# A change to a kernel

A Trainium2 kernel in Tile. Each change is traced through the code before it is run; then its result is given, and at the end why.

## The inputs

From the reference program:

~~~python
D_MODEL = 1024
BATCH = 1
SEQ = 1024
DEPTH = 2
BLOCK = 128
A_HEADS = 8
A_HEAD_DIM = 64
A_WIDTH = A_HEADS * A_HEAD_DIM
DILATED = ((128, 1), (512, 4), (2048, 16))
B_WIDTH = D_MODEL - A_WIDTH
SCONV_WIDTH = 3
IN_SPLITS = (A_WIDTH, A_WIDTH, A_WIDTH, B_WIDTH, B_WIDTH, B_WIDTH)
IN_WIDTH = sum(IN_SPLITS)
RET_HEADS = 4
RET_KDIM = D_MODEL // RET_HEADS
RET_VDIM = 2 * D_MODEL // RET_HEADS
RET_CHUNK = 128
ROPE_BASE = 10000.0
D_FF = 2816
FFN_CONV_WIDTH = 3
EPS = 1e-6
N_EVEN = (DEPTH + 1) // 2
N_ODD = DEPTH // 2
kernel_name = "hybrid_dilated_shortconv_retention_trunk"
_drawn_inputs = setup_inputs
def setup_inputs(seed: int = 0) -> dict:
    key = jax.random.key(seed)
    ks = jax.random.split(key, 24)
    nrm = lambda k, shape, s: jax.random.normal(k, shape, jnp.float32) * s
    gain = lambda k, shape: 1.0 + 0.02 * jax.random.normal(k, shape, jnp.float32)
    D = D_MODEL
    return {
        "x": jax.random.normal(ks[0], (BATCH, SEQ, D), jnp.float32),
        "even_norm": gain(ks[1], (N_EVEN, D)),
        "even_w_in": nrm(ks[2], (N_EVEN, D, IN_WIDTH), D ** -0.5),
        "even_q_gain": gain(ks[3], (N_EVEN, A_HEAD_DIM)),
        "even_k_gain": gain(ks[4], (N_EVEN, A_HEAD_DIM)),
        "even_sconv_w": nrm(ks[5], (N_EVEN, SCONV_WIDTH, B_WIDTH), SCONV_WIDTH ** -0.5),
        "even_w_out": nrm(ks[6], (N_EVEN, A_WIDTH + B_WIDTH, D), (A_WIDTH + B_WIDTH) ** -0.5),
        "odd_norm": gain(ks[7], (N_ODD, D)),
        "ret_wq": nrm(ks[8], (N_ODD, D, RET_HEADS * RET_KDIM), D ** -0.5),
        "ret_wk": nrm(ks[9], (N_ODD, D, RET_HEADS * RET_KDIM), D ** -0.5),
        "ret_wv": nrm(ks[10], (N_ODD, D, RET_HEADS * RET_VDIM), D ** -0.5),
        "ret_wg": nrm(ks[11], (N_ODD, D, RET_HEADS * RET_VDIM), D ** -0.5),
        "ret_gn_gain": gain(ks[12], (N_ODD, RET_HEADS, RET_VDIM)),
        "ret_wo": nrm(ks[13], (N_ODD, RET_HEADS * RET_VDIM, D), (RET_HEADS * RET_VDIM) ** -0.5),
        "ffn_norm": gain(ks[14], (DEPTH, D)),
        "ffn_w_up": nrm(ks[15], (DEPTH, D, 2 * D_FF), D ** -0.5),
        "ffn_conv_w": nrm(ks[16], (DEPTH, FFN_CONV_WIDTH, 2 * D_FF), FFN_CONV_WIDTH ** -0.5),
        "ffn_w_down": nrm(ks[17], (DEPTH, D_FF, D), D_FF ** -0.5),
    }
def setup_inputs(seed=0):
    import zlib
    import numpy as np
    out = dict(_drawn_inputs(seed))
    spreads = {}
    factors = {'even_q_gain': 8.0,
     'even_k_gain': 8.0,
     'odd_norm': 3.258,
     'ret_gn_gain': 6.847,
     'ffn_norm': 2.822}
    for name, (base, spread) in spreads.items():
        noise = np.random.default_rng([zlib.crc32(name.encode()), seed]).standard_normal(out[name].shape)
        drawn = base * np.exp(spread * noise) if base else spread * noise
        out[name] = __import__('jax').numpy.asarray(drawn.astype(out[name].dtype))
    for name, factor in factors.items():
        out[name] = (out[name] * factor).astype(out[name].dtype)
    return out
~~~

## The kernel

This version passes the check below. Parts that the changes do not touch are left out, as marked.

~~~python
from itertools import chain
import numpy as np
import concourse.bass as bass
import concourse.tile as tile
from concourse import mybir
F32 = mybir.dt.float32
F32R = mybir.dt.float32r
AF = mybir.ActivationFunctionType
ALU = mybir.AluOpType
P = 128
T = 1024
D = 1024
NT = T // P
KT = D // P
HALF = 512
DFF = 2816
NFF = DFF // P
AH = 8
EPS = 1e-6
RAW = 3
HL = 6
FILL = 3
PLAN = "s0 q0 s1 q1 r0 t0 s2 q2 c0 r1 t1 s3 q3 c1 r2 t2 c2 r3 h3 t3 c3 h4"
PLAN_LATE = "t0 c0 s2 q2 t1 s3 q3 c1 r2 t2 c2 r3 t3 h3 c3 h4"
SFILL = ((1, 1, 2), (1, 0, 2))
OFILL = ((0, 1, 1, 0), (1, 1, 1, 0))
MIX = (0, 0, 0, 0, 3, 3, 2)
LAST_MIX = (0, 0, 0, 0, 3, 0, 0)
PAIRS = ((0, 2), (1, 3), (4, 6), (5, 7))
ORDER = tuple(t for p in PAIRS for t in p)
PASSES = ((0, 0), (0, 1), (1, 0))
def _constants():
    ident = np.eye(P, dtype=np.float32)
    delta = np.arange(P)[:, None] - (np.arange(T)[None, :] - (T - P))
    count = np.zeros((P, T), np.int64)
    for window, dil in ((128, 1), (512, 4), (2048, 16)):
        count += (delta >= 0) & (delta % dil == 0) & (delta // dil <= window // dil)
    mask = np.where(count > 0, np.log(np.maximum(count, 1)), -1e30).astype(np.float32)
    tri = np.ones((P, HALF), np.float32)
    tri[:, :P] = np.triu(np.ones((P, P), np.float32))
    half = 128
    inv = np.float32(10000.0) ** (-np.arange(half, dtype=np.float32) / np.float32(half))
    ang = (np.arange(T, dtype=np.float32)[:, None] * inv[None, :]).astype(np.float32).astype(np.float64)
    cos, sin = np.cos(ang).T, np.sin(ang).T
    rot = np.zeros((4, 2, P, 4, HALF), np.float32)
    t = np.arange(T, dtype=np.float64)
    for h in range(4):
        lg = np.log1p(-(2.0 ** (-5.0 - h)))
        dq, dk = np.exp(lg * (t - HALF)), np.exp(lg * (HALF - t)) / 16.0
        for i, tab in enumerate((cos * dq, sin * dq, cos * dk, sin * dk)):
            for s in range(2):
                rot[h, s, :, i, :] = tab[:, s * HALF : (s + 1) * HALF]
    return {"c_ident": ident, "c_mask": mask, "c_tri": tri, "c_rot": rot}
def trunk(tc, a):
    nc = tc.nc
    act, dve, pool, pe, sync = nc.scalar, nc.vector, nc.gpsimd, nc.tensor, nc.sync
    PSUM = bass.MemoryType.PSUM
    uid = [0]
    def nm(s):
        uid[0] += 1
        return f"{s}_{uid[0]}"
    class Pool:
        def __init__(self, name, side="left", space=None):
            kw = {} if space is None else {"space": space}
            self.cm = tc.tile_pool(name=nm(name), bufs=1, side=side, **kw)
            self.p = self.cm.__enter__()
        def tile(self, shape, tag, bufs=1, dt=F32):
            return self.p.tile(shape, dt, tag=tag, name=nm(tag), bufs=bufs)
        def close(self):
            self.cm.__exit__(None, None, None)
    def psum_pool(name):
        return Pool(name, space=PSUM)
    def f(ap):
        return ap.bitcast(F32)
    def split(hi, lo, src, eng=None):
        act.copy(hi, src)
        (eng or pool).tensor_tensor(lo, src, f(hi), ALU.subtract)
    cp = Pool("cp")
    wp = Pool("wp")
    xp = Pool("xp")
    sm = Pool("sm")
    ident = cp.tile([P, P], "ident")
    mhalf = cp.tile([P, 8], "mhalf")
    cols = cp.tile([P, 30], "cols")
    qgain = cp.tile([P, 1], "qgain")
    xb = xp.tile([P, NT, D], "xb")
    def load(src, n=512):
        raw = wp.tile([P, 512], "raw", RAW)
        sync.dma_start(out=raw if n == 512 else raw.rearrange("p (a n) -> p a n", n=n), in_=src)
        return raw
    def hilo(src, into=None, eng=None):
        hl = wp.tile([P, 2, 512], "hl", HL, F32R) if into is None else into
        split(hl[:, 0, :], hl[:, 1, :], src, eng)
        return hl
    def col_block(w, c0, half):
        return load(w[half * 512 : (half + 1) * 512, c0 : c0 + P].rearrange("(a p) n -> p a n", p=P), P)
    def row_block(w, r, c0):
        return load(w[r * P : (r + 1) * P, c0 : c0 + 512])
    def w_cols(w, c0):
        b = [hilo(col_block(w, c0, i)) for i in range(2)]
        return lambda s, k: b[k // 4][:, s, (k % 4) * P : (k % 4 + 1) * P]
    def w_rows(w, r):
        return [hilo(row_block(w, r, hf * 512)) for hf in range(2)]
    def rsqrt_mean(out, ss, n, width):
        pool.tensor_scalar(out, ss, 1.0 / n, EPS, ALU.mult, ALU.add)
        pool.tensor_tensor(out, out, mhalf[:, :width], ALU.pow)
    def row_gains(g, parts):
        for i, t in enumerate(parts):
            sync.dma_start(out=t, in_=g[0:1, i * HALF : (i + 1) * HALF].to_broadcast([P, HALF]))
        return parts
    def inverse_rms(xt, junk):
        ss = sm.tile([P, 1], "ss", 4)
        act.activation(junk, xt, AF.Square, accum_out=ss)
        r = sm.tile([P, 1], "rr", 8)
        rsqrt_mean(r, ss, D, 1)
        return r
    def normed(xt, r, g, xn):
        for i in range(2):
            cs = slice(i * HALF, (i + 1) * HALF)
            dve.scalar_tensor_tensor(xn[:, cs], xt[:, cs], r, g[i], ALU.mult, ALU.mult)
        return xn
    def turn(xn, h, bank):
        pt = bank()
        for k in range(4):
            pe.transpose(pt[:, k * P : (k + 1) * P], xn[:, (4 * h + k) * P : (4 * h + k + 1) * P], ident)
        return pt.rearrange("p (k t) -> p k t", k=4)
    def combine(n, pts, xc, t12, t34):
        ts = slice(n * P, (n + 1) * P)
        b11, b12, b21, b22 = pts
        t1, t2, t3, t4 = (
            t[:, i * HALF : (i + 1) * HALF].rearrange("p (k t) -> p k t", k=4) for t in (t12, t34) for i in range(2)
        )
        def put(b, src, eng):
            split(xc[b][:, 0, :, ts], xc[b][:, 1, :, ts], src, eng)
        act.copy(t4, b12)
        dve.tensor_tensor(t1, t4, b11, ALU.subtract)
        put(0, b11, dve)
        dve.tensor_tensor(t3, b22, t4, ALU.subtract)
        dve.tensor_tensor(t2, b22, t1, ALU.subtract)
        put(2, b22, dve)
        dve.tensor_tensor(t4, t2, b21, ALU.subtract)
        put(1, b21, dve)
        for b, t in ((3, t1), (5, t3), (4, t2), (6, t4)):
            put(b, t, pool)
    def strassen(w, c1, c2, xc, fp, banks, out, spare=None):
        np_ = len(banks)
        width = HALF // np_
        helper = pool if np_ == 1 else dve
        def product(u, hl, b, first=True):
            for k in range(4):
                for i, (ws, xs) in enumerate(PASSES):
                    pe.matmul(
                        u, hl[:, ws, k * P : (k + 1) * P], xc[b][:, xs, k, cols_],
                        start=(first and k == 0 and i == 0), stop=(k == 3 and i == 2), skip_group_check=True,
                    )
        def half(u, i):
            return u.rearrange("p (a b t) -> p a b t", a=2, b=2)[:, ps_ : ps_ + 2 // np_, i, :]
        def v(u):
            return u.rearrange("p (a t) -> p a t", t=256)
        def s_tile():
            return fp.tile([P, 512], "s", 3)
        hl = {}
        def weights(name, src, into=None):
            if name not in hl:
                hl[name] = hilo(src, into, helper)
        for n, bank in enumerate(banks):
            cols_, ps_ = slice(n * width, (n + 1) * width), n
            if n == 0:
                a11 = col_block(w, c1, 0)
                weights(11, a11)
                a21, a22 = col_block(w, c2, 0), col_block(w, c2, 1)
                s1, s2, s3 = s_tile(), s_tile(), s_tile()
                dve.tensor_tensor(s1, a21, a22, ALU.add)
                dve.tensor_tensor(s2, s1, a11, ALU.subtract)
                helper.tensor_tensor(s3, a11, a21, ALU.subtract)
                a12 = col_block(w, c1, 1)
                weights(12, a12)
                u1, u2 = fp.tile([P, T], "u", 4), fp.tile([P, T], "u", 4)
            x, y, wb, z = (bank()[:, :width] for _ in range(4))
            product(x, hl[11], 0)
            act.copy(half(u1, 0), v(x))
            if n == 0:
                weights(22, a22)
            yield
            product(y, hl[12], 1)
            dve.tensor_tensor(half(u1, 0), half(u1, 0), v(y), ALU.add)
            if n == 0:
                weights("s2", s2)
            yield
            product(wb, hl[22], 6)
            if n == 0:
                weights("s1", s1)
                s4 = s_tile()
                helper.tensor_tensor(s4, a12, s2, ALU.subtract)
            yield
            product(x, hl["s2"], 4, False)
            act.copy(half(u1, 1), v(x))
            if n == 0:
                weights("s3", s3)
            yield
            product(z, hl["s1"], 3)
            act.copy(half(u2, 1), v(z))
            if n == 0:
                weights("s4", s4, spare() if spare else None)
            yield
            product(x, hl["s3"], 5, False)
            dve.tensor_tensor(half(u2, 1), half(u2, 1), v(x), ALU.add)
            act.copy(half(u2, 0), v(x))
            dve.tensor_tensor(half(u2, 0), half(u2, 0), v(wb), ALU.subtract)
            yield
            product(z, hl["s4"], 2, False)
            dve.tensor_tensor(half(u1, 1), half(u1, 1), v(z), ALU.add)
            if n == np_ - 1:
                out += [u1, u2]
            yield
    def sweep(lhs, ws, tiles, bank, after=None):
        n = len(ws)
        for t in tiles:
            for hf in range(2):
                o = bank()
                for j in range(n):
                    for i, (ls, w) in enumerate(PASSES):
                        pe.matmul(
                            o, lhs[j](ls, t), ws[j][hf][:, w, :],
                            start=(j == 0 and i == 0), stop=(j == n - 1 and i == 2),
                        )
                xs = xb[:, t, hf * 512 : (hf + 1) * 512]
                dve.tensor_tensor(xs, xs, o, ALU.add)
            if after:
                after(t)
            yield
    def run(gen):
        for _ in gen:
            pass
    xtp = Pool("xtp")
    xT = xtp.tile([P, 2, KT, T], "xT", dt=F32R)
    vp = Pool("vp")
    vf = vp.tile([P, NT, HALF], "vf")
    np_ = Pool("nrm", "right")
    w_in = a["even_w_in"][0]
    def load_x(t):
        sync.dma_start(out=xb[:, t, :], in_=a["x"][0, t * P : (t + 1) * P, :])
    load_x(0)
    sync.dma_start(out=ident, in_=a["c_ident"])
    g0 = row_gains(a["even_norm"][0:1], [np_.tile([P, HALF], f"g{i}") for i in range(2)])
    load_x(1)
    r0 = np_.tile([P, P], "r0")
# ... lines 248 to 259 left out
    def sconv(k, j):
        return cols[:, 4 * k + j : 4 * k + j + 1]
    def gncol(h, j):
        return cols[:, 12 + 4 * h + j : 13 + 4 * h + j]
    ps = psum_pool("ps1")
    def n_bank():
        return ps.tile([P, 512], "n", 4)
    def n_rows(t):
        xn = np_.tile([P, D], "xn", 2)
        return normed(xb[:, t, :], inverse_rms(xb[:, t, :], xn), g0, xn)
    xn = n_rows(0)
    for t in range(NT):
        pts = [turn(xn, h, n_bank) for h in range(2)]
# ... lines 273 to 282 left out
    dve.tensor_scalar(qgain, cols[:, 28:29], cols[:, 29:30], 0.125, ALU.mult, ALU.mult)
    def natural(w, c0, half, banks):
        for k in range(KT):
            hl = early.pop(0) if early else hilo(row_block(w, k, c0))
            for t in range(4):
                t0 = (half * 4 + t) * P
                for i, (xs, ws) in enumerate(PASSES):
                    pe.matmul(
                        banks[t], xT[:, xs, k, t0 : t0 + P], hl[:, ws, :],
                        start=(k == 0 and i == 0), stop=(k == KT - 1 and i == 2),
                    )
    flip = [0]
    def four_banks():
        flip[0] ^= 1
        return [ps.tile([P, 512], "nu"[flip[0]], 4) for _ in range(4)]
    xq = xb.rearrange("p (c two) d -> p c two d", two=2)
    for isk in (1, 0):
        for half in range(2):
            banks = four_banks()
            natural(w_in, 512 * isk, half, banks)
            for t in range(4):
                tt = half * 4 + t
                sq = np_.tile([P, 512], "sq", 2)
                act.activation(sq, banks[t], AF.Square)
                ss = np_.tile([P, AH], "ss8", 4)
                dve.tensor_reduce(ss, sq.rearrange("p (h d) -> p h d", h=AH), mybir.AxisListType.X, ALU.add)
                r = np_.tile([P, AH], "rr8", 4)
# ... lines 310 to 317 left out
        banks = four_banks()
# ... lines 319 to 325 left out
    msk = tp.tile([P, T], "msk")
    sync.dma_start(out=msk, in_=a["c_mask"])
    def halves(w, c0):
        hl = w_cols(w, c0)
        for hf in range(2):
            u = ps.tile([P, 512], "u", 2)
            for k in range(KT):
                for i, (ws, xs) in enumerate(PASSES):
                    pe.matmul(
                        u, hl(ws, k), xT[:, xs, k, hf * 512 : (hf + 1) * 512],
                        start=(k == 0 and i == 0), stop=(k == KT - 1 and i == 2),
                    )
                yield None
            yield slice(hf * 512, (hf + 1) * 512), u
    def gated_conv(c):
        z = tp.tile([P, T], "z")
# ... lines 342 to 357 left out
    def softmax(qk, head, qb):
        h0 = head * 64
        probs = []
        for i in (2 * qb, 2 * qb + 1):
            nk = (i + 1) * P
            pr_ = tp.tile([P, T], "p", 4)
            mx = None
            for k0 in range(0, nk, 512):
                n = min(512, nk - k0)
                sp = ps.tile([P, 512], "s", 3)
# ... lines 368 to 372 left out
                m2 = tp.tile([P, 1], "mx", 8)
# ... lines 374 to 378 left out
            ng = tp.tile([P, 1], "ng", 4)
            dve.tensor_scalar(ng, mx, -1.0, None, ALU.mult)
            dn = tp.tile([P, 1], "dn", 4)
            act.activation(pr_[:, :nk], pr_[:, :nk], AF.Exp, bias=ng, accum_out=dn)
            rd = tp.tile([P, 1], "rd", 4)
# ... lines 384 to 387 left out
    def weigh(probs, vh, st, head, qb, fill):
        h0 = head * 64
        pv = ps.tile([P, 256], "pv")
        def product(ph, blocks):
            for kb, col, n in blocks:
                for s in range(2):
                    pe.matmul(
                        pv[:, 256 - n :], vh[:, kb, head].rearrange("p s d -> p (s d)"),
                        ph[:, s, col : col + n], start=(kb == 0 and s == 0), stop=(kb == 2 * qb + 1 and s == 1),
                    )
        held = None
        for kg in range(qb + 1):
            pt = ps.tile([P, 512], "pt", 2)
# ... lines 401 to 407 left out
            ph = tp.tile([P, 2, 512], "ph", 2, dt=F32R)
# ... lines 409 to 416 left out
        tmp = tp.tile([64, 256], "pvt", 2)
        act.copy(tmp, pv[64:128, :])
        dve.tensor_tensor(st[h0 : h0 + 64, qb * 256 : (qb + 1) * 256], pv[0:64, :], tmp, ALU.add)
    def heads(pr, fill):
        qk = tp.tile([P, 2, 2, T], "qk", dt=F32R)
        for half in range(2):
            for s in (1, 0):
                pt = ps.tile([P, 512], "pt", 2)
# ... lines 425 to 436 left out
    def values(pr):
        vh = tp.tile([P, NT, 2, 2, 64], "vh", dt=F32R)
        vs = vf[:, :, pr * P : (pr + 1) * P].rearrange("p t (h d) -> p t h d", h=2)
        act.copy(vh[:, :, :, 0, :], vs)
        dve.tensor_tensor(vh[:, :, :, 1, :], vs, f(vh[:, :, :, 0, :]), ALU.subtract)
        return vh
    w_out = a["even_w_out"][0]
    mix = {}
    def gather(js, into, src=None):
        for j in js:
            hl = into.tile([P, 2, T], "h" if j == 6 else f"ab{j}", dt=F32R)
            split(hl[:, 0, :], hl[:, 1, :], xb[:, j, :] if src is None else src, dve if j in (1, 5, 0, 6) else None)
            mix[j] = hl
            if src is None:
                load_x(j)
    def project(js, tiles, bank, after=None):
        return sweep(
            [lambda s, t, h=mix[j]: h[:, s, t * P : (t + 1) * P] for j in js],
            [w_rows(w_out, (j // 2) + (4 if j % 2 else 0)) for j in js], tiles, bank, after,
        )
    def u_bank():
        return ps.tile([P, 512], "u", 2)
# ... lines 459 to 473 left out
    steps = filler()
    def fill(n):
        for _ in range(n):
            next(steps, None)
    units = [(pr, qb, head) for pr in range(4) for qb in range(4) for head in range(2)]
    st3 = tp.tile([P, T], "st3")
    at = {"heads": 1, "values": 1, "pairs": 0}
    qk, vh = heads(0, lambda n: None), values(0)
    held = softmax(qk, 0, 0)
    for n, (pr, qb, head) in enumerate(units):
        probs = held
        if n + 1 < len(units):
            pr2, qb2, head2 = units[n + 1]
            if pr2 != pr:
                qk = heads(pr2, fill)
                at["heads"] += 1
                if pr2 == 3:
                    load_x(6)
            held = softmax(qk, head2, qb2)
        fill(FILL)
        weigh(probs, vh, st3 if pr == 3 else xb[:, 2 * pr, :], head, qb, fill)
        if n + 1 < len(units) and pr2 != pr:
            vh = values(pr2)
            at["values"] += 1
            at["pairs"] += 1
    run(steps)
    mp = mix["mp"]
    gather((6,), mp, st3)
    tp.close()
    ps.close()
    ps = psum_pool("ps3")
    def o_bank():
        return ps.tile([P, 512], "o", 4)
    def b_bank():
        return ps.tile([P, 512], "b", 4)
    for js in ((0, 2), (4,)):
        run(project(js, ORDER, o_bank))
    mix["ab"].close()
    wk = Pool("wk")
    xcp = {}
    def open_xc():
        for b in (2, 5, 3, 4, 6, 1, 0):
            xcp[b] = Pool("xc", "right")
    def close_xc(*parts):
        for b in parts:
            xcp[b].close()
    def xc_tiles():
        return [xcp[b].tile([P, 2, 4, HALF], "xc", dt=F32R) for b in range(7)]
    open_xc()
    def u_tile():
        return mp.tile([P, T], "u", 4)
    def h_tile():
        return mp.tile([P, 2, T], "h", dt=F32R)
    class Norming:
        def __init__(self, g):
            self.g = row_gains(g, [wk.tile([P, HALF], "s", 3) for _ in range(2)])
            self.r, self.rows, self.pts = {}, {}, {}
        def play(self, plan, xc=None, sweep=None, head=None):
            for what, n in plan.split():
                n = int(n)
                if what in "sh":
                    for _ in range(2 if what == "s" else n):
                        next(sweep if what == "s" else head)
                elif what == "q":
                    self.r[n] = [
                        inverse_rms(xb[:, t, :], wk.tile([P, T], "s", 3, mybir.dt.bfloat16)) for t in PAIRS[n]
                    ]
                elif what == "r":
                    self.rows[n] = [normed(xb[:, t, :], r, self.g, u_tile()) for t, r in zip(PAIRS[n], self.r[n])]
                elif what == "t":
                    self.pts[n] = [turn(xn, h, b_bank) for h in range(2) for xn in self.rows[n]]
                else:
                    combine(n, self.pts[n], xc, u_tile(), u_tile())
    def first_block(w, c1, c2, xc):
        us = []
        def spare():
            return h_tile().rearrange("p s (a n) -> p (s a) n", a=2)[:, :2, :]
        return strassen(w, c1, c2, xc, Both, (o_bank, b_bank), us, spare), us
    class Both:
        @staticmethod
        def tile(shape, tag, bufs):
            return (mp if tag == "u" else wk).tile(shape, tag, bufs)
    xc = xc_tiles()
    nrm = Norming(a["ffn_norm"][0:1])
    head = first_block(a["ffn_w_up"][0], 0, NFF * P, xc)
    nrm.play(PLAN, xc, project((6,), ORDER, o_bank), head[0])
    def ffn(l, xc, head, tail):
        w_up, w_down = a["ffn_w_up"][l], a["ffn_w_down"][l]
        cc = wk.tile([P, 132], "cc")
        cw = a["ffn_conv_w"][l].rearrange("k (j c) -> k j c", c=P)
        def conv_columns():
            rows = u_tile()
            sync.dma_start(out=rows[:88, :P], in_=cw[0:2].rearrange("k j c -> (k j) c"))
            sync.dma_start(out=rows[:44, P : 2 * P], in_=cw[2])
            pc = o_bank()
            pe.transpose(pc[:, :88], rows[:88, :P], ident[:88, :88])
            pe.transpose(pc[:, 88:132], rows[:44, P : 2 * P], ident[:44, :44])
            dve.tensor_copy(cc, pc[:, :132])
        def wcol(k, j):
            return cc[:, 44 * k + j : 44 * k + j + 1]
        def conv(j, us, ranges):
            cs = u_tile(), u_tile()
            if len(ranges) == 1:
                h = h_tile()
                h = [h[:, :, :HALF], h[:, :, HALF:]]
            else:
                h = [wp.tile([P, 2, HALF], "hl", HL, F32R) for _ in ranges]
            for t0, t1 in ranges:
                for jj, u, c in ((NFF + j, us[1], cs[1]), (j, us[0], cs[0])):
                    act.mul(c[:, t0:t1], u[:, t0:t1], wcol(2, jj))
                    for d in (1, 2):
                        s0 = max(t0, d)
                        dve.scalar_tensor_tensor(
                            c[:, s0:t1], u[:, s0 - d : t1 - d], wcol(2 - d, jj), c[:, s0:t1], ALU.mult, ALU.add
                        )
                c = cs[0][:, t0:t1]
                act.activation(c, c, AF.Silu)
                dve.tensor_tensor(c, c, cs[1][:, t0:t1], ALU.mult)
                for i in range(t0, t1, HALF):
                    split(h[i // HALF][:, 0], h[i // HALF][:, 1], cs[0][:, i : i + HALF])
            return h
        def down(j, h, tiles, after=None):
            def lhs(s, t):
                return h[t // 4][:, s, t % 4 * P : (t % 4 + 1) * P]
            return sweep([lhs], [w_rows(w_down, j)], tiles, o_bank, after)
        d = iter(())
        for j in range(NFF):
            last = j == NFF - 1
            us = head[1] if j == 0 else []
            steps = head[0] if j == 0 else strassen(w_up, j * P, (NFF + j) * P, xc, Both, (b_bank,), us)
            for n, _ in enumerate(steps):
                for _ in range((MIX, LAST_MIX)[last][n]):
                    next(d, None)
            if j == 0:
                conv_columns()
            h = conv(j, us, ((0, HALF), (HALF, T)) if last else ((0, T),))
            run(d)
            if not last:
                d = down(j, h, range(NT))
        tail(lambda tiles, after=None: down(NFF - 1, h, tiles, after))
    nxt = {}
    def to_ret(down):
        nxt["xc"] = xc_tiles()
        nrm = Norming(a["odd_norm"][0:1])
        nxt["head"] = first_block(a["ret_wq"][0], 0, P, nxt["xc"])
        nrm.play(PLAN, nxt["xc"], down(ORDER), nxt["head"][0])
    ffn(0, xc, head, to_ret)
    dp = Pool("dp", space=bass.MemoryType.DRAM)
    scr = dp.tile([48, P, T], "scr")
    xc = nxt["xc"]
    pairs = []
    for h in range(4):
        for name, n in (("ret_wq", 2), ("ret_wk", 2), ("ret_wv", 4), ("ret_wg", 4)):
            pairs += [(a[name][0], (h * n + i) * P, name == "ret_wg") for i in range(0, n, 2)]
    def fetch(t, h, i, n, half):
        ts = slice(half * HALF, (half + 1) * HALF)
        sync.dma_start(out=t, in_=scr[h * 12 + i : h * 12 + i + n, :, ts].rearrange("a p t -> p a t"))
        return t
    def table(t, h, half, s):
        sync.dma_start(out=t, in_=a["c_rot"][h, half, :, 2 * s : 2 * s + 2, :])
        return t
    def pair_tile():
        return u_tile().rearrange("p (a t) -> p a t", a=2)
    def fetch_q(h, half):
        q = f(h_tile()).rearrange("p s (a t) -> p s a t", a=2)
        return table(q[:, 0], h, half, 0), fetch(q[:, 1], h, 0, 2, half)
    def fetch_k(h, half):
        return table(rt[0].tile([P, 2, HALF], "tab"), h, half, 1), fetch(pair_tile(), h, 2, 2, half)
    rt = {}
    wo = a["ret_wo"][0]
    def rotate(s, tab, raw):
        u0, u1, cs, sn = raw[:, 0, :], raw[:, 1, :], tab[:, 0, :], tab[:, 1, :]
        dst = rt[1].tile([P, 2, 2, HALF], f"qk{s}", dt=F32R)
        r = rt[0].tile([P, 2, HALF], "kf") if s else pair_tile()
        for i in range(2):
            t = wk.tile([P, HALF], "s", 3)
            dve.tensor_tensor(t, u1, (sn, cs)[i], ALU.mult)
            dve.tensor_tensor(r[:, i, :], u0, (cs, sn)[i], ALU.mult)
            (dve if i == s else pool).tensor_tensor(r[:, i, :], r[:, i, :], t, (ALU.subtract, ALU.add)[i])
        split(dst[:, 0], dst[:, 1], r, dve if s else pool)
        return dst, r
    def values_h(vt, bank=b_bank):
        v = rt[2].tile([P, 2, 4, HALF], "v", dt=F32R)
        for t in range(4):
            pt = bank()
            for c in range(4):
                pe.transpose(pt[:, c * P : (c + 1) * P], vt[:, c, t * P : (t + 1) * P], ident)
            act.copy(v[:, 0, t, :], pt)
            dve.tensor_tensor(v[:, 1, t, :], pt, f(v[:, 0, t, :]), ALU.subtract)
        return v
    SOFF = (0, 512, 896, 1152)
    def scores(q, k):
        sT = rt[3].tile([P, 2, 1280], "sT", dt=F32R)
        for j in range(4):
# ... lines 668 to 675 left out
            t = wk.tile([P, HALF], "s", 3)
# ... lines 677 to 679 left out
    def key_rows(kf):
        kn = rt[3].tile([P, 4, HALF], "ky", dt=F32R).rearrange("p t (s d) -> p t s d", s=2)
        for t in range(4):
            pt = b_bank()
            for d in range(2):
                pe.transpose(pt[:, d * P : (d + 1) * P], kf[:, d, t * P : (t + 1) * P], ident)
            act.copy(kn[:, t, 0, :], pt[:, :256])
            dve.tensor_tensor(kn[:, t, 1, :], pt[:, :256], f(kn[:, t, 0, :]), ALU.subtract)
        return kn
    def first_state(kn, v):
# ... lines 690 to 697 left out
        st = rt[3].tile([P, 2, 2, HALF], "st", dt=F32R)
# ... lines 699 to 702 left out
    def outputs(half, q, v, sT, st):
        y = f(rt[3].tile([P, 4, HALF], "ky", dt=F32R))
        for t in range(4):
# ... lines 706 to 714 left out
            bs, mv, r = rt[3].tile([P, 6], "bs", 2), rt[3].tile([P, 2], "mv", 2), sm.tile([P, 1], "rr", 8)
# ... lines 716 to 721 left out
    def gated(h, y, gt, last):
        yT = [yp.tile([P, 2, 2, HALF], "ya", dt=F32R)]
        yT.append(
            h_tile().rearrange("p s (c t) -> p s c t", c=2) if last else yp.tile([P, 2, 2, HALF], "yb", dt=F32R)
        )
        for c in range(4):
            pt = b_bank()
            for t in range(4):
                pe.transpose(pt[:, t * P : (t + 1) * P], y[:, t, c * P : (c + 1) * P], ident)
            dve.scalar_tensor_tensor(gt[:, c, :], pt, gncol(h, c), gt[:, c, :], ALU.mult, ALU.mult)
            d = yT[c // 2][:, :, c % 2]
            split(d[:, 0], d[:, 1], gt[:, c, :], (pool, dve)[c % 2])
        return yT
    def wo_sweep(half, h, yT, g, tiles, after=None):
        def lhs(j):
            return lambda s, t: yT[g][:, s, j, (t - 4 * half) * P : (t - 4 * half + 1) * P]
        return sweep(
            [lhs(j) for j in range(2)], [w_rows(wo, h * 4 + 2 * g + j) for j in range(2)], tiles, o_bank, after
        )
    def fetch_v(h, half):
        return fetch(rt[0].tile([P, 4, HALF], "vt"), h, 4, 4, half)
    def fetch_g(h, half):
        return fetch(rt[3].tile([P, 4, HALF], "gt"), h, 8, 4, half)
    unit0 = {}
    def last_block(steps):
        raw_q = fetch_q(0, 0)
        raw_k = fetch(pair_tile(), 0, 2, 2, 0)
        yield next(steps)
        close_xc(0)
        rt[0] = Pool("rt0")
        unit0["v"] = fetch_v(0, 0)
        unit0["tri"] = rt[0].tile([P, HALF], "tri")
        sync.dma_start(out=unit0["tri"], in_=a["c_tri"])
        yield next(steps)
        close_xc(1)
        rt[1] = Pool("rt1")
        unit0["q"] = rotate(0, *raw_q)
        unit0["k"] = rotate(1, table(rt[0].tile([P, 2, HALF], "tab"), 0, 0, 1), raw_k)
        yield next(steps)
        close_xc(6)
        rt[2] = Pool("rt2")
        unit0["vs"] = values_h(unit0["v"], o_bank)
        yield from steps
        close_xc(4, 3, 5, 2)
        rt[3] = Pool("rt3")
    for n, (w, c0, gate) in enumerate(pairs):
        us = [] if n else nxt["head"][1]
        steps = strassen(w, c0, c0 + P, xc, Both, (b_bank,), us) if n else nxt["head"][0]
        run(steps if n + 1 < len(pairs) else last_block(steps))
        for i, u in enumerate(us):
            if gate:
                act.activation(u, u, AF.Silu)
            act.dma_start(out=scr[2 * n + i], in_=u)
    yp = Pool("yp")
    units = [(h, half) for h in range(4) for half in range(2)]
    (q, _), (k, kf) = unit0["q"], unit0["k"]
    v, gt = unit0["vs"], fetch_g(0, 0)
    steps = iter(())
    for n, (h, half) in enumerate(units):
        more = n + 1 < len(units)
        sT = scores(q, k)
        fill(SFILL[half][0])
# ... lines 784 to 795 left out
        if more:
            run(steps)
        else:
            fill(2)
        yT = gated(h, y, gt, not more)
        if not more:
            run(steps)
            nrm = Norming(a["ffn_norm"][1:2])
            nrm.play("q0 r0 q1 r1")
        if more:
            gt = fetch_g(*units[n + 1])
            tiles = range(4 * half, 4 * half + 4)
            steps = chain(*[wo_sweep(half, h, yT, g, tiles) for g in range(2)])
    run(wo_sweep(half, h, yT, 0, ORDER[4:]))
    for p in (yp, rt[3], rt[2], rt[1], rt[0]):
        p.close()
    open_xc()
    xc = xc_tiles()
    head = first_block(a["ffn_w_up"][1], 0, NFF * P, xc)
    nrm.play(PLAN_LATE, xc, wo_sweep(half, h, yT, 1, ORDER[4:]), head[0])
    def to_out(down):
        run(down(range(NT), lambda t: sync.dma_start(out=a["out"][0, t * P : (t + 1) * P, :], in_=xb[:, t, :])))
    ffn(1, xc, head, to_out)
    close_xc(0, 1, 6, 4, 3, 5, 2)
    for p in (ps, dp, wk, mp, sm, xp, wp, cp):
        p.close()
_INS = [
    "x", "even_norm", "even_w_in", "even_q_gain", "even_k_gain", "even_sconv_w", "even_w_out",
    "odd_norm", "ret_wq", "ret_wk", "ret_wv", "ret_wg", "ret_gn_gain", "ret_wo",
    "ffn_norm", "ffn_w_up", "ffn_conv_w", "ffn_w_down",
]
def kernel(**inputs):
    import concourse.bacc as bacc
    from concourse.bass_utils import run_bass_kernel_spmd
    nc = bacc.Bacc("TRN2", target_bir_lowering=False, num_devices=1)
    arrays, aps = {}, {}
    for name, v in [(n, inputs[n]) for n in _INS] + list(_constants().items()):
        v = np.ascontiguousarray(v)
        arrays[f"in_{name}"] = v
        aps[name] = nc.dram_tensor(f"in_{name}", v.shape, mybir.dt.from_np(v.dtype), kind="ExternalInput").ap()
    aps["out"] = nc.dram_tensor("out_0", (1, T, D), F32, kind="ExternalOutput").ap()
    with tile.TileContext(nc) as tc:
        trunk(tc, aps)
    r = run_bass_kernel_spmd(nc, [arrays], core_ids=[0])
    return r.results[0]["out_0"]
~~~

## The check

Each version is built for the chip and then run in the instruction-level simulator with its race detector on. The run must end, and the outputs must be finite and agree with the reference within bounds. A version can fail by a data race, a semaphore race, a deadlock, NaN or inf, wrong values, a read of memory that it has not written, or a refusal by the build. The simulator fills memory that was never written with NaN and refuses most reads of bytes that still belong to an earlier tile. Tile gives a tile its slot at its first write; tiles of one tag take their slots in the order in which the code first writes them, while other ready work may be reordered; a deadlock over slots is found when the kernel is built.

## Change 1, to the kernel above

~~~diff
--- before.py
+++ after.py
@@ -17,17 +17,21 @@
 NFF = DFF // P
 AH = 8
 EPS = 1e-6
-RAW = 3
-HL = 6
+RAW = 5
+HL = 7
+KH = NFF // 2
+AHEAD = 3
 FILL = 3
-PLAN = "s0 q0 s1 q1 r0 t0 s2 q2 c0 r1 t1 s3 q3 c1 r2 t2 c2 r3 h3 t3 c3 h4"
-PLAN_LATE = "t0 c0 s2 q2 t1 s3 q3 c1 r2 t2 c2 r3 t3 h3 c3 h4"
+PLAN = "s0 q0 s1 q1 r0 t0 s2 q2 c0 r1 t1 s3 q3 c1 r2 t2 c2 r3 h4 t3 c3 h4"
+PLAN_LATE = "t0 c0 s2 q2 t1 s3 q3 c1 r2 t2 c2 r3 t3 h4 c3 h4"
+PLAN_DOWN = (
+    "a0 d2 a1 d2 a2 d2 a3 d5 A0 A1 b0 b1 B0 B1",
+    "d3 t0 c0 d3 t1 c1 d3 h1 d2 b2 A2 B2 b3 h1 t2 c2 h2 A3 B3 t3 c3 h4",
+)
 SFILL = ((1, 1, 2), (1, 0, 2))
 OFILL = ((0, 1, 1, 0), (1, 1, 1, 0))
-MIX = (0, 0, 0, 0, 3, 3, 2)
-LAST_MIX = (0, 0, 0, 0, 3, 0, 0)
-PAIRS = ((0, 2), (1, 3), (4, 6), (5, 7))
-ORDER = tuple(t for p in PAIRS for t in p)
+PAIRS = (((0, 2), (1, 3), (4, 6), (5, 7)), ((0, 4), (1, 5), (2, 6), (3, 7)))
+ORDER = tuple(t for p in PAIRS[0] for t in p)
 PASSES = ((0, 0), (0, 1), (1, 0))
 def _constants():
     ident = np.eye(P, dtype=np.float32)
@@ -62,6 +66,8 @@
     class Pool:
         def __init__(self, name, side="left", space=None):
             kw = {} if space is None else {"space": space}
+            if space is None:
+                kw["reuse_waits"] = "tile"
             self.cm = tc.tile_pool(name=nm(name), bufs=1, side=side, **kw)
             self.p = self.cm.__enter__()
         def tile(self, shape, tag, bufs=1, dt=F32):
@@ -142,7 +148,7 @@
         put(1, b21, dve)
         for b, t in ((3, t1), (5, t3), (4, t2), (6, t4)):
             put(b, t, pool)
-    def strassen(w, c1, c2, xc, fp, banks, out, spare=None):
+    def strassen(w, c1, c2, xc, fp, banks, out, spare=None, lay=0):
         np_ = len(banks)
         width = HALF // np_
         helper = pool if np_ == 1 else dve
@@ -154,6 +160,8 @@
                         start=(first and k == 0 and i == 0), stop=(k == 3 and i == 2), skip_group_check=True,
                     )
         def half(u, i):
+            if lay:
+                return u.rearrange("p (b a t) -> p b a t", a=2, b=2)[:, i, ps_ : ps_ + 2 // np_, :]
             return u.rearrange("p (a b t) -> p a b t", a=2, b=2)[:, ps_ : ps_ + 2 // np_, i, :]
         def v(u):
             return u.rearrange("p (a t) -> p a t", t=256)
@@ -175,6 +183,8 @@
                 helper.tensor_tensor(s3, a11, a21, ALU.subtract)
                 a12 = col_block(w, c1, 1)
                 weights(12, a12)
+                if np_ == 2:
+                    yield
                 u1, u2 = fp.tile([P, T], "u", 4), fp.tile([P, T], "u", 4)
             x, y, wb, z = (bank()[:, :width] for _ in range(4))
             product(x, hl[11], 0)
@@ -525,30 +535,33 @@
     def h_tile():
         return mp.tile([P, 2, T], "h", dt=F32R)
     class Norming:
-        def __init__(self, g):
+        def __init__(self, g, lay=0):
             self.g = row_gains(g, [wk.tile([P, HALF], "s", 3) for _ in range(2)])
+            self.pairs = PAIRS[lay]
             self.r, self.rows, self.pts = {}, {}, {}
         def play(self, plan, xc=None, sweep=None, head=None):
             for what, n in plan.split():
                 n = int(n)
-                if what in "sh":
+                if what in "sdh":
                     for _ in range(2 if what == "s" else n):
-                        next(sweep if what == "s" else head)
-                elif what == "q":
-                    self.r[n] = [
-                        inverse_rms(xb[:, t, :], wk.tile([P, T], "s", 3, mybir.dt.bfloat16)) for t in PAIRS[n]
-                    ]
-                elif what == "r":
-                    self.rows[n] = [normed(xb[:, t, :], r, self.g, u_tile()) for t, r in zip(PAIRS[n], self.r[n])]
+                        next(head if what == "h" else sweep)
+                elif what in "qab":
+                    for i in {"q": (0, 1), "a": (0,), "b": (1,)}[what]:
+                        t = self.pairs[n][i]
+                        self.r[t] = inverse_rms(xb[:, t, :], wk.tile([P, T], "s", 3, mybir.dt.bfloat16))
+                elif what in "rAB":
+                    for i in {"r": (0, 1), "A": (0,), "B": (1,)}[what]:
+                        t = self.pairs[n][i]
+                        self.rows[t] = normed(xb[:, t, :], self.r[t], self.g, u_tile())
                 elif what == "t":
-                    self.pts[n] = [turn(xn, h, b_bank) for h in range(2) for xn in self.rows[n]]
+                    self.pts[n] = [turn(self.rows[t], h, b_bank) for h in range(2) for t in self.pairs[n]]
                 else:
                     combine(n, self.pts[n], xc, u_tile(), u_tile())
-    def first_block(w, c1, c2, xc):
+    def first_block(w, c1, c2, xc, lay=0):
         us = []
         def spare():
             return h_tile().rearrange("p s (a n) -> p (s a) n", a=2)[:, :2, :]
-        return strassen(w, c1, c2, xc, Both, (o_bank, b_bank), us, spare), us
+        return strassen(w, c1, c2, xc, Both, (o_bank, b_bank), us, spare, lay), us
     class Both:
         @staticmethod
         def tile(shape, tag, bufs):
@@ -557,7 +570,118 @@
     nrm = Norming(a["ffn_norm"][0:1])
     head = first_block(a["ffn_w_up"][0], 0, NFF * P, xc)
     nrm.play(PLAN, xc, project((6,), ORDER, o_bank), head[0])
-    def ffn(l, xc, head, tail):
+    dp = Pool("dp", space=bass.MemoryType.DRAM)
+    hs = dp.tile([NFF, P, T], "hs")
+    ts = dp.tile([KH, P, HALF], "ts")
+    def down_steps(w):
+        q = {}
+        pools = {"a": Pool("qa"), "b": None}
+        def tile(tag="b"):
+            if pools["b"] is None and tag == "b":
+                close_xc(6, 4, 3, 5, 2)
+                pools["b"] = Pool("qb")
+            return pools[tag].tile([P, HALF], "q", KH if tag == "a" else 4 * KH)
+        def lhs(i, j, k, into=None):
+            t = tile() if into is None else into
+            sync.dma_start(out=t, in_=hs[j * KH + k, :, i * HALF : (i + 1) * HALF])
+            return t
+        def raw():
+            return wp.tile([P, HALF], "raw", RAW)
+        def rhs(i, j, k):
+            return row_block(w, i * KH + k, j * HALF)
+        def s_tile():
+            return wk.tile([P, HALF], "s", 3)
+        def add(o, x, y, op, eng=dve):
+            eng.tensor_tensor(o, x, y, op)
+            return o
+        def load_1(k):
+            q["11", k] = lhs(0, 0, k, tile("a"))
+            return q["11", k], rhs(0, 0, k)
+        def load_2(k):
+            q["12", k] = lhs(0, 1, k)
+            return q["12", k], rhs(1, 0, k)
+        def plain(k, l, r):
+            return [(hilo(l), hilo(r, None, dve))]
+        def load_56(k):
+            q["22", k] = lhs(1, 1, k)
+            r = u_tile()
+            sync.dma_start(out=r, in_=w[k * P : (k + 1) * P, :])
+            return lhs(1, 0, k, raw()), q["22", k], r[:, :HALF], r[:, HALF:], rhs(1, 1, k)
+        def make_56(k, a21, a22, b11, b12, b22):
+            s1, t1 = add(s_tile(), a21, a22, ALU.add), add(s_tile(), b12, b11, ALU.subtract)
+            p5 = hilo(s1), hilo(t1)
+            q["s2", k] = s2 = add(tile(), s1, q["11", k], ALU.subtract)
+            q["t2", k] = t2 = add(tile(), b22, t1, ALU.subtract)
+            add(q["11", k], q["11", k], a21, ALU.subtract, pool)
+            return [p5, (hilo(s2, None, dve), hilo(t2, None, dve))]
+        def load_37(k):
+            return rhs(1, 1, k), rhs(0, 1, k)
+        def make_37(k, b22, b12):
+            s4, t3 = add(q["12", k], q["12", k], q["s2", k], ALU.subtract), add(s_tile(), b22, b12, ALU.subtract)
+            return [(hilo(s4, None, dve), hilo(b22)), (hilo(q["11", k]), hilo(t3, None, dve))]
+        def quarter(src, eng=None):
+            hl = wp.tile([P, 2, 512], "hl", HL, F32R)
+            split(hl[:, 0, :256], hl[:, 1, :256], src, eng)
+            return hl
+        def load_4(k):
+            return (rhs(1, 0, k),)
+        def make_4(k, b21):
+            t4 = add(q["t2", k], b21, q["t2", k], ALU.subtract)
+            r = quarter(q["22", k][:, :256]), hilo(t4, None, dve)
+            act.dma_start(out=ts[k], in_=t4)
+            return [r]
+        def load_4b(k):
+            t4, a22 = raw(), raw()
+            sync.dma_start(out=t4, in_=ts[k])
+            sync.dma_start(out=a22[:, :256], in_=hs[KH + k, :, HALF + 256 : T])
+            return t4, a22
+        def make_4b(k, t4, a22):
+            return [(quarter(a22[:, :256]), hilo(t4, None, dve))]
+        x, y = [o_bank() for _ in range(4)], [b_bank() for _ in range(4)]
+        def product(l, r, banks, cols, start, stop):
+            for o, c in zip(banks, cols):
+                for i, (ls, ws) in enumerate(PASSES):
+                    pe.matmul(
+                        o, l[:, ls, c * P : (c + 1) * P], r[:, ws, :],
+                        start=(start and i == 0), stop=(stop and i == 2), skip_group_check=True,
+                    )
+        def evict(banks, t0, j):
+            for n, o in enumerate(banks):
+                c = xb[:, t0 + n, j * HALF : (j + 1) * HALF]
+                dve.tensor_tensor(c, c, o, ALU.add)
+        four, two = range(4), range(2)
+        groups = (
+            (load_1, plain, [(x, four, True)], lambda: evict(x, 0, 0)),
+            (load_2, plain, [(y, four, True)], lambda: evict(y, 0, 0)),
+            (load_56, make_56, [(y, four, True), (x, four, False)], lambda: (evict(y, 4, 1), evict(x, 0, 1))),
+            (load_37, make_37, [(y, four, False), (x, four, False)], lambda: (evict(y, 0, 1), evict(x, 4, 1))),
+            (load_4, make_4, [(x[:2], two, False)], lambda: evict(x[:2], 4, 0)),
+            (load_4b, make_4b, [(x[2:], two, False)], lambda: evict(x[2:], 6, 0)),
+        )
+        steps = [(g, k) for g in range(len(groups)) for k in range(KH)]
+        loaded, made = {}, {}
+        for n in range(-2 * AHEAD, len(steps)):
+            m = n + 2 * AHEAD
+            if m < len(steps):
+                g, k = steps[m]
+                loaded[m] = groups[g][0](k)
+            m = n + AHEAD
+            if 0 <= m < len(steps):
+                g, k = steps[m]
+                made[m] = groups[g][1](k, *loaded.pop(m))
+            if n < 0:
+                yield
+                continue
+            g, k = steps[n]
+            for (l, r), (banks, cols, start) in zip(made.pop(n), groups[g][2]):
+                product(l, r, banks, cols, start and k == 0, k == KH - 1)
+            if k == KH - 1:
+                groups[g][3]()
+            if (g, k) == (4, KH - 1):
+                for p in "ba":
+                    pools[p].close()
+            yield
+    def ffn(l, xc, head, lay, tail):
         w_up, w_down = a["ffn_w_up"][l], a["ffn_w_down"][l]
         cc = wk.tile([P, 132], "cc")
         cw = a["ffn_conv_w"][l].rearrange("k (j c) -> k j c", c=P)
@@ -571,54 +695,57 @@
             dve.tensor_copy(cc, pc[:, :132])
         def wcol(k, j):
             return cc[:, 44 * k + j : 44 * k + j + 1]
-        def conv(j, us, ranges):
+        def conv(j, us):
             cs = u_tile(), u_tile()
-            if len(ranges) == 1:
-                h = h_tile()
-                h = [h[:, :, :HALF], h[:, :, HALF:]]
-            else:
-                h = [wp.tile([P, 2, HALF], "hl", HL, F32R) for _ in ranges]
-            for t0, t1 in ranges:
-                for jj, u, c in ((NFF + j, us[1], cs[1]), (j, us[0], cs[0])):
-                    act.mul(c[:, t0:t1], u[:, t0:t1], wcol(2, jj))
-                    for d in (1, 2):
-                        s0 = max(t0, d)
-                        dve.scalar_tensor_tensor(
-                            c[:, s0:t1], u[:, s0 - d : t1 - d], wcol(2 - d, jj), c[:, s0:t1], ALU.mult, ALU.add
-                        )
-                c = cs[0][:, t0:t1]
-                act.activation(c, c, AF.Silu)
-                dve.tensor_tensor(c, c, cs[1][:, t0:t1], ALU.mult)
-                for i in range(t0, t1, HALF):
-                    split(h[i // HALF][:, 0], h[i // HALF][:, 1], cs[0][:, i : i + HALF])
-            return h
-        def down(j, h, tiles, after=None):
-            def lhs(s, t):
-                return h[t // 4][:, s, t % 4 * P : (t % 4 + 1) * P]
-            return sweep([lhs], [w_rows(w_down, j)], tiles, o_bank, after)
-        d = iter(())
+            for jj, u, c in ((NFF + j, us[1], cs[1]), (j, us[0], cs[0])):
+                act.mul(c, u, wcol(2, jj))
+                for d in (1, 2):
+                    dve.scalar_tensor_tensor(c[:, d:], u[:, :-d], wcol(2 - d, jj), c[:, d:], ALU.mult, ALU.add)
+            act.activation(cs[0], cs[0], AF.Silu)
+            dve.tensor_tensor(cs[0], cs[0], cs[1], ALU.mult)
+            return cs[0]
+        held = []
+        def store():
+            for j, h in held:
+                act.dma_start(out=hs[j], in_=h)
+            held.clear()
+        done = [0]
+        def advance(n):
+            for _ in range(n):
+                next(d[0])
+            done[0] += n
+        def until(g):
+            advance(2 * AHEAD + g * KH - done[0])
+        d = []
         for j in range(NFF):
-            last = j == NFF - 1
             us = head[1] if j == 0 else []
-            steps = head[0] if j == 0 else strassen(w_up, j * P, (NFF + j) * P, xc, Both, (b_bank,), us)
+            steps = head[0] if j == 0 else strassen(
+                w_up, j * P, (NFF + j) * P, xc, Both, (b_bank,), us, lay=lay
+            )
             for n, _ in enumerate(steps):
-                for _ in range((MIX, LAST_MIX)[last][n]):
-                    next(d, None)
+                if n == 2:
+                    store()
+                if j == NFF - 1 and n >= 1:
+                    if n == 1:
+                        close_xc(0, 1)
+                        d.append(down_steps(w_down))
+                    advance(1)
             if j == 0:
                 conv_columns()
-            h = conv(j, us, ((0, HALF), (HALF, T)) if last else ((0, T),))
-            run(d)
-            if not last:
-                d = down(j, h, range(NT))
-        tail(lambda tiles, after=None: down(NFF - 1, h, tiles, after))
+            held.append((j, conv(j, us)))
+        advance(4)
+        store()
+        tail(until, d[0])
     nxt = {}
-    def to_ret(down):
+    def to_ret(until, down):
+        until(4)
+        nrm = Norming(a["odd_norm"][0:1], 1)
+        nrm.play(PLAN_DOWN[0], sweep=down)
+        open_xc()
         nxt["xc"] = xc_tiles()
-        nrm = Norming(a["odd_norm"][0:1])
-        nxt["head"] = first_block(a["ret_wq"][0], 0, P, nxt["xc"])
-        nrm.play(PLAN, nxt["xc"], down(ORDER), nxt["head"][0])
-    ffn(0, xc, head, to_ret)
-    dp = Pool("dp", space=bass.MemoryType.DRAM)
+        nxt["head"] = first_block(a["ret_wq"][0], 0, P, nxt["xc"], 1)
+        nrm.play(PLAN_DOWN[1], nxt["xc"], down, nxt["head"][0])
+    ffn(0, xc, head, 0, to_ret)
     scr = dp.tile([48, P, T], "scr")
     xc = nxt["xc"]
     pairs = []
@@ -766,7 +893,7 @@
         rt[3] = Pool("rt3")
     for n, (w, c0, gate) in enumerate(pairs):
         us = [] if n else nxt["head"][1]
-        steps = strassen(w, c0, c0 + P, xc, Both, (b_bank,), us) if n else nxt["head"][0]
+        steps = strassen(w, c0, c0 + P, xc, Both, (b_bank,), us, lay=1) if n else nxt["head"][0]
         run(steps if n + 1 < len(pairs) else last_block(steps))
         for i, u in enumerate(us):
             if gate:
@@ -813,10 +940,27 @@
     xc = xc_tiles()
     head = first_block(a["ffn_w_up"][1], 0, NFF * P, xc)
     nrm.play(PLAN_LATE, xc, wo_sweep(half, h, yT, 1, ORDER[4:]), head[0])
-    def to_out(down):
-        run(down(range(NT), lambda t: sync.dma_start(out=a["out"][0, t * P : (t + 1) * P, :], in_=xb[:, t, :])))
-    ffn(1, xc, head, to_out)
-    close_xc(0, 1, 6, 4, 3, 5, 2)
+    def to_out(until, down):
+        def put(t, cs=slice(0, D)):
+            sync.dma_start(out=a["out"][0, t * P : (t + 1) * P, cs], in_=xb[:, t, cs])
+        until(4)
+        next(down)
+        next(down)
+        for t in range(4):
+            put(t)
+            next(down)
+        for t in (6, 7):
+            put(t, slice(HALF, D))
+        for _ in range(5):
+            next(down)
+        next(down)
+        next(down)
+        for t in (4, 5):
+            put(t)
+        run(down)
+        for t in (6, 7):
+            put(t, slice(0, HALF))
+    ffn(1, xc, head, 0, to_out)
     for p in (ps, dp, wk, mp, sm, xp, wp, cp):
         p.close()
 _INS = [
@@ -827,7 +971,7 @@
 def kernel(**inputs):
     import concourse.bacc as bacc
     from concourse.bass_utils import run_bass_kernel_spmd
-    nc = bacc.Bacc("TRN2", target_bir_lowering=False, num_devices=1)
+    nc = bacc.Bacc("TRN2", target_bir_lowering=False, num_devices=1, dynamic_dma_scratch_size=1024)
     arrays, aps = {}, {}
     for name, v in [(n, inputs[n]) for n in _INS] + list(_constants().items()):
         v = np.ascontiguousarray(v)
~~~

### Trace

1. Hunks in order.
- Constants: RAW 3→5, HL 6→7, new KH = 11 and AHEAD = 3, new plans, and PAIRS in two layouts.
- Pool: passes `reuse_waits="tile"` for SBUF and DRAM pools that give no `space`.
- strassen: `lay` changes `half()`; a new yield comes before u1, u2 when np_ is 2, touching tag "s" (wk) and hl.
- Norming: letters d, a, b, A, B; r and rows are keyed by tile.
- down_steps: DRAM `hs`, `ts`; pools qa, qb; o and b banks; raw, hl, s, u.
- ffn: conv returns cs[0], which is stored to hs.
- to_ret and to_out: interleave the down steps.
- Retention pairs use lay=1. DMA scratch becomes 1024.

2. Is the algebra of down_steps right? x = P1, evicted to C11; y = P2 = A12·B21, evicted to C11. Then y = P5 goes to C22, and x = P1+P6 goes to C12. Then y += S4·B22 is evicted to C12, giving P1+P6+P5+P3. x += S3·T3 goes to C22, giving P5+P1+P6+P7. Last, x += A22·(B21−T2) goes to C21 in two halves, tiles 4,5 and 6,7. S3 is formed by `add(q["11", k], q["11", k], a21, ALU.subtract, pool)` after s2 has read A11. All four quadrants match the Winograd form.

3. Do the flags agree? `start and k == 0` with i == 0 starts each bank once, for x in group 0 and y in groups 1 and 2. x carries on with start False, and no other group opens in its banks. The PSUM page allows a synchronised read in the middle of a group, so the evictions of x keep the sum.

4. Are the hs reads after their stores? At j = 21 the loop advances for n = 1..6, which loads m = 0..5, that is hs[0..5]. `advance(4)` loads m = 6..9. Block 20 was stored at n == 2, and `store()` writes block 21 before m = 10 onward. hs[21] is first loaded at m = 21. ts[k] is written by make_4(k) at n = 41+k and loaded at n = 49+k. Both orders hold in the code, and the dependencies follow it.

5. Space, in bytes per partition: cp about 704, wp 5·2048 + 7·4096 = 38912, xb 32768, sm about 384, mp 16384 + 8192 = 24576, wk 6144 + about 544. That sums to about 104032. Seven xc tiles add 114688, giving 218720. The limit is 229376, less whatever scratch is kept; the argument requests 1024, which would leave 228352. qa is 11·2048 and qb is 44·2048, 112640 together, below the 114688 freed. qb holds 12, 22, s2 and t2, 44 tiles in 44 slots. With five xc still open, qa's 22528 is below the 32768 freed by `close_xc(0, 1)`. The attention phase has left-out lines (gated_conv, heads, softmax, filler), so its total cannot be formed here.

6. Stack order of pools: the xc pools open 2,5,3,4,6,1,0 and close 0,1 and then 6,4,3,5,2. Products 0 and 1 are traced before n == 1 closes their operands. The pools close "ba" at step n = 54. In to_ret, until(4) reaches 50 yields, so n = 43 is done; PLAN_DOWN[0] has d = 2+2+2+5 = 11, ending at n = 54. `open_xc()` follows. PLAN_DOWN[1] has d = 3+3+3+2 = 11, ending at n = 65, without StopIteration.

7. Layout 1: pairs (0,4),(1,5),(2,6),(3,7) put tiles 0..3 in i = 0 and 4..7 in i = 1. `"p (b a t) -> p b a t"` with index i selects the same halves, shape [P,2,256] or [P,1,256]. The head yields 15 times, 8 of them in each plan (4+4, and 1+1+2+4), leaving 7 for the j = 0 or first-pair loop.

8. Are rows normed only when complete? a0..a3 read tiles 0..3 after n = 43; b0, b1 read tiles 4, 5 after n = 54; b2, b3 read tiles 6, 7 after all 11 d steps. Data order is right.

9. u slots in PLAN_DOWN: A0 A1 B0 B1 fill four. t0 frees rows 0 and 4, and c0 takes two. Slots come from a free pool, so the non-adjacent pair can be used. Later u1 plus two rows, or plus two combine tiles, stay at three. That closes.

10. raw and hl depth: load_56 uses 2 raw per step, and up to four steps of loads can precede the make, 8 against 5 slots. A waiting load needs make(m−3), which depends only on earlier loads. One step needs at most 4 hl of 7. No cycle appears there.

11. Tag "s" in wk, three slots, is now used by four parties in to_ret. Norming takes two for its gains: `self.g = row_gains(g, [wk.tile([P, HALF], "s", 3) for _ in range(2)])`. Their last reader is the last `normed`, B3 in PLAN_DOWN[1]. Each a or b takes one as junk: `wk.tile([P, T], "s", 3, mybir.dt.bfloat16)`. make_56 and make_37 are past by then (makes have reached m = 46 at n = 43), so down_steps adds none.

12. The question is what the early h1 takes. Its first `next(head)` runs the n == 0 branch to the new yield: `s1, s2, s3 = s_tile(), s_tile(), s_tile()`, and s_tile is `fp.tile([P, 512], "s", 3)`, where Both sends any tag but "u" to wk. All three are written before that yield: `dve.tensor_tensor(s1, a21, a22, ALU.add)`, then s2 and s3. So first writes on the tag run: g0, g1, junk a0..a3, junk b0, b1, s1, s2, s3, junk b2, junk b3.

13. By hand: g0 and g1 hold two slots. The six junks pass through the third in turn. s1 takes the third. s2 = s1 − a11 needs a slot. s1 cannot be freed, since s2's own instruction and the later `weights("s1", s1)` read it. g0 and g1 cannot be freed before A2, B2, A3, B3. B2 and B3 need r[6] and r[7], whose Square activations write the junks of b2 and b3. Those junks come behind s2 and s3 in the tag's order, and no slot is free even if they could pass s2. The ring is: s2 waits for g; g waits for B3; B3 waits for junk b3; junk b3 waits for a slot behind s2.

14. Does the passing order avoid this? PLAN keeps `r3` before its first h, so every gain reader and junk precedes s1. PLAN_LATE likewise has r3 before h4. Only PLAN_DOWN[1] puts `h1` ahead of `b2 A2 B2 b3` and `A3 B3`. No second "s" pool stands in to_ret; `first_block(..., 1)` uses the same Both. The suspicion stays open and becomes the finding.

15. Remaining places: to_out advances 2+4+5 = 11 steps before tiles 4,5 go out, and sends tiles 6,7 in halves after their evictions. conv's shifted slices `c[:, d:]`, `u[:, :-d]` match in length. Beyond the space of step 5, the scratch change touches only Pool-queue DMAs, and none is printed. Pool-engine work has SBUF operands only. These close.

16. Weighing: arithmetic, DRAM order, layout and the known space hold. The slot ring on "s" in to_ret does not depend on timing, and the build meets it before anything is simulated. The unseen handling of `reuse_waits` is a small doubt. The forecast is a deadlock over slots found at build.

Verdict before the run: it deadlocks (chance of passing: 5 in 100).

### Result

The version deadlocked.

~~~text
DeadlockException: Deadlock detected!
Tile s_2156_10670 (needed by I-10673, InstTensorTensor from kernel.py::182) is waiting for a slot of tag 's' of pool 'wk_1108' (bufs=3); all of that tag's slots are held by s_2036_10190, s_2037_10191, s_2155_10669.
Tile raw_2202_11021 (needed by I-11022, InstDMACopy from kernel.py::95) is waiting for a slot of tag 'raw' of pool 'wp_2' (bufs=5); all of that tag's slots are held by raw_2151_10660, raw_2153_10665, raw_2158_10675, raw_2199_11014, raw_2201_11019.
If the tiles on a line above must be live at the same time, raise bufs= for their tag or give some of them another tag.
  line 981, in kernel: with tile.TileContext(nc) as tc:
~~~

## Trying a fix

Step 13 found this ring. In the message, s_2036 and s_2037 are the gains, s_2155 is s1 and the waiting s_2156 is s2. The raw line follows from it: the weight blocks wait for readers behind s2. The patch moves the early h1 in PLAN_DOWN[1] behind B3.

~~~diff
--- before.py
+++ after.py
@@ -27,5 +27,5 @@
 PLAN_DOWN = (
     "a0 d2 a1 d2 a2 d2 a3 d5 A0 A1 b0 b1 B0 B1",
-    "d3 t0 c0 d3 t1 c1 d3 h1 d2 b2 A2 B2 b3 h1 t2 c2 h2 A3 B3 t3 c3 h4",
+    "d3 t0 c0 d3 t1 c1 d5 b2 A2 B2 b3 A3 B3 h1 t2 c2 h3 t3 c3 h4",
 )
 SFILL = ((1, 1, 2), (1, 0, 2))
~~~

Every gain reader and junk tile now precedes s1, so s2 and s3 find slots. The plan keeps 11 d steps and 8 head steps. Tag u peaks at four: the rows fill it, t2 frees two for c2, and u1 comes only after c2. No space is added. The risk left is a fault in the later FFN, pool reuse or `reuse_waits` that the early deadlock hid. Chance of passing: 77 in 100.

The patched version passed the check.

The pass confirms that the slot ring is gone and that the check finds no second fault behind it; the patched version was not run on a chip. The patch cures the fault for the check. It gives up a part of the overlap: the head's first step is now traced after the last two down steps and B3, and A3 and B3 come before t2. The larger RAW and HL, `reuse_waits` and the smaller scratch passed only together, so none is proven alone.

## Why change 1 failed

The deciding rule is that a tile takes its slot at its first write, and that tiles of one tag are first written in the order of the code. It comes from the stated check. A junk tile traced behind s2 and s3 therefore cannot pass them, however ready its Square is. The added `if np_ == 2: yield` ends the head's first step sooner, but only after those writes.

Before the change, `PLAN` and `PLAN_LATE` put `r3` before the first `h`, so no gain waited for a reader or a junk tile traced behind s1, s2 and s3.

On a chip. The build stops while the instructions are being ordered, so no program exists and nothing reaches a chip.

The trace in hindsight. Steps 11 to 13 decided it, with step 14 on the older plans.

Step 1 is false in "SBUF and DRAM pools that give no `space`": `dp` gives `space=bass.MemoryType.DRAM`, so only SBUF pools get `reuse_waits`. Step 15 is false in "advances 2+4+5 = 11 steps before tiles 4,5 go out": two more `next(down)` calls precede them, so 2+4+5+2 = 13.

Step 10 is too loose in "A waiting load needs make(m−3)". With two raw tiles per step and five slots, the second raw tile of load_56 at m can get a slot only after make(m−2) has read one of its own. That make also rests only on earlier loads, so the conclusion of no cycle there stands.

The byte sums of step 5, 104032 and 218720, recount correctly. The attention space it left open is settled by the patched version, as is the doubt over `reuse_waits` in step 16: neither stops the build or the run.

To carry over. When a plan string is reordered so that another generator starts earlier, list the first writes of every shared tag in the new order and check that long-held tiles, such as gains, have had their last reader, or that enough slots remain for the newcomer's tiles to be live together.
